# A change to a kernel

A Trainium2 kernel in raw Bass. Each change is traced through the code before it is run; then its result is given, and at the end why.

## The inputs

From the reference program:

~~~python
D_MODEL = 1024
BATCH = 1
SEQ = 256
DEPTH = 2
N_META = 16
GRID_W = 64
GLA_HEADS = 4
GLA_DK = 64
GLA_DV = 128
GLA_KEY = GLA_HEADS * GLA_DK
GLA_VAL = GLA_HEADS * GLA_DV
GLA_RANK = 16
GLA_TAU = 16.0
CHUNK = 64
ATT_HEADS = 8
ATT_KV_HEADS = 2
HEAD_DIM = 64
ATT_Q = ATT_HEADS * HEAD_DIM
ATT_KV = ATT_KV_HEADS * HEAD_DIM
Q_BLOCK = 128
ROPE_THETA = 10000.0
D_FF = 2816
EPS = 1e-6
IN_SIZES = (GLA_KEY, GLA_KEY, GLA_VAL, GLA_VAL, GLA_RANK, GLA_RANK,
            ATT_Q, ATT_KV, ATT_KV, D_MODEL, D_MODEL)
D_IN = sum(IN_SIZES)
SPLIT_POINTS = tuple(int(s) for s in np.cumsum(IN_SIZES)[:-1])
N_MIXERS = 2
N_CONV_LAYERS = (DEPTH + N_MIXERS - 1) // N_MIXERS
N_ATTN_LAYERS = DEPTH // N_MIXERS
CONV_WIDTH = 3
N_HEADS = 16
KV_LATENT = 128
N_IDX_HEADS = 8
IDX_DIM = 64
TOPK_MAX = 256
ATTN_IN_WIDTH = N_HEADS * KV_LATENT + KV_LATENT + N_IDX_HEADS * IDX_DIM + IDX_DIM + N_IDX_HEADS
N_BUCKETS = 32
MAX_DISTANCE = 128
N_GROUPS = 8
EXPERTS_PER_GROUP = 8
LN_EPS = 1e-5
def setup_inputs(seed=0):
    out = dict(first_inputs(seed))
    for name, value in second_inputs(seed + 1).items():
        if name != "x":
            out[name + "_2"] = value
    return out
def setup_inputs(seed=0):
    import zlib
    import numpy as np
    out = dict(_drawn_inputs(seed))
    spreads = {}
    factors = {'gla_gn': 3.408,
     'q_norm': 8.0,
     'k_norm': 8.0,
     'b_merge': 7.234,
     'kv_norm_g_2': 8.0,
     'kidx_ln_g_2': 6.977,
     'kidx_ln_b_2': 8.0,
     'router_bg_2': 8.0,
     'router_be_2': 8.0}
    for name, (base, spread) in spreads.items():
        noise = np.random.default_rng([zlib.crc32(name.encode()), seed]).standard_normal(out[name].shape)
        drawn = base * np.exp(spread * noise) if base else spread * noise
        out[name] = __import__('jax').numpy.asarray(drawn.astype(out[name].dtype))
    for name, factor in factors.items():
        out[name] = (out[name] * factor).astype(out[name].dtype)
    return out
~~~

## The kernel

This version passes the check below. Parts that the changes do not touch are left out, as marked.

~~~python
from contextlib import ExitStack
import numpy as np
import concourse.bass as bass
from concourse import mybir
ALU = mybir.AluOpType
ACT = mybir.ActivationFunctionType
AX = mybir.AxisListType
F32 = mybir.dt.float32
F32R = mybir.dt.float32r
I32 = mybir.dt.int32
P = 128
D = 1024
KD = D // P
SEQ, META = 256, 16
# ... lines 15 to 35 left out
HIGHS, CHUNK = 3, 1408
class Layout:
    def __init__(self):
        self.at, self.n = {}, 0
    def add(self, name, n):
        self.at[name] = (self.n, n)
        self.n += n
    def __call__(self, buf, name, rows=P):
        a, n = self.at[name]
        return buf[0:rows, a:a + n]
def const_layout():
    c = Layout()
    for name, n in (("mean_d", 128), ("eps_rms", 1), ("eps_ln", 1), ("ident", 128), ("ones", 128), ("mean128", 128),
                    ("mean64", 128), ("swap", 128), ("before", 128), ("sum4", 32), ("low", 64), ("high", 64),
# ... lines 50 to 54 left out
def small_layout():
    s = Layout()
    for name, n in (("gains", 48), ("final", 8), ("gla_b", 8), ("gla_gn", 8), ("qn", 2), ("kn", 2),
                    ("bmerge", 32), ("convk", 24), ("kvg", 1), ("kig", 1), ("kib", 1), ("rb", 144),
                    ("ln1g", 16), ("ln1b", 16), ("ln2g", 16), ("ln2b", 16), ("rel", COPIES * NH2), ("gla_w", 512)):
        s.add(name, n)
    return s
def constants():
    c = const_layout()
    out = np.zeros((P, c.n), np.float32)
    def put(name, v):
        a, n = c.at[name]
# ... lines 67 to 81 left out
    put("before", p[:, None] < p[None])
# ... lines 83 to 124 left out
class Steps:
    def __init__(self, eng, own):
        self.eng, self.own, self.sent, self.seen, self.last = eng, own, {}, {}, None
    def done(self, ins, sem=None):
        sem = sem or self.own
        self.sent[sem] = self.sent.get(sem, 0) + 1
        ins.then_inc(sem, 1)
        self.last = (sem, self.sent[sem])
    def settle(self):
        self.eng.wait_ge(*self.last)
    def need(self, sem, k=1):
        self.seen[sem] = self.seen.get(sem, 0) + k
        self.eng.wait_ge(sem, self.seen[sem])
def weight_plan(w):
# ... lines 139 to 142 left out
    def cols(label, src, ranges):
        def view(buf):
            n = sum(b - a for a, b in ranges)
            v = buf[:, 0:KD * n].rearrange("p (k n) -> p k n", k=KD)
            at, out = 0, []
            for a, b in ranges:
                out.append((v[:, :, at:at + b - a], rows(src, a, b)))
                at += b - a
# ... lines 151 to 252 left out
GATE_BANKS, WOVEN_BANK = (5, 6), 7
# ... lines 254 to 257 left out
def build_model(nc, w, cst_dram, small_dram, h0_dram, table_dram, out_dram):
    CL, SL = const_layout(), small_layout()
    with ExitStack() as ctx:
# ... lines 261 to 270 left out
        def sem(name):
            return ctx.enter_context(nc.semaphore(name))
        CST, SM = sb("CST", [P, CL.n]), sb("SM", [P, SL.n])
        H = sb("H", [P, KD, T])
        XN = sb("XN", [P, KD, T], twin=True)
        SQ = sb("SQ", [P, KD, T], twin=True)
        RS = sb("RS", [P, T])
        RW = sb("RW", [P, KD, 72])
        IDS = sb("IDS", [1, MORE + 1], I32)
        RING_B = [sb(f"wring{i}", [P, SLOT], twin=True) for i in range(RING)]
        RING_B.append(sb("wring3", [P, HIGHS * CHUNK], twin=True))
        ARENA = sb("ARENA", [P, ARENA_N], twin=True)
        bank = [ctx.enter_context(nc.psum_tensor(f"bank{i}", [P, 512], F32)) for i in range(8)]
        X2, R2 = H[:, :, 0:SEQ], XN[:, :, 0:SEQ]
        def const(name, rows=P):
            return CL(CST, name, rows)
        def small(name, rows=P):
            return SL(SM, name, rows)
        class Arena:
            def __init__(self, start=0):
                self.n = start
            def __call__(self, *shape):
                n = int(np.prod(shape))
                v = ARENA[:, self.n:self.n + n]
                self.n += n
                assert self.n <= ARENA_N, self.n
                names = "abcd"[:len(shape)]
                kw = {names[i]: shape[i] for i in range(1, len(shape))}
                return v.rearrange(f"p ({' '.join(names)}) -> p {' '.join(names)}", **kw) if kw else v
        bank_full = {e: [sem(f"bank{b}_full_{e}") for b in range(8)] for e in ("act", "dve")}
        bank_free = {e: [sem(f"bank{b}_free_{e}") for b in range(8)] for e in ("act", "dve")}
        act_step, dve_step = sem("act_step"), sem("dve_step")
        w_ready = [sem(f"w_ready{i}") for i in range(RING)]
        half_used = sem("half_sum_done")
# ... lines 305 to 311 stand in the diff
        rw_ready = sem("router_weights_ready")
        h_tile = sem("h_tile")
        sum_tile = sem("sum_tile")
        x_tile = sem("x_tile")
        sq_ready = sem("sq_ready")
        std_ready = sem("std_ready")
        xn_ready = sem("xn_ready")
        gate_scaled, silu_ready = sem("gate_scaled"), sem("silu_ready")
        hid_ready = sem("hid_ready")
        a2d, a2p = sem("act_result_for_dve"), sem("act_result_for_pe")
        d2a, d2p = sem("dve_result_for_act"), sem("dve_result_for_pe")
        rows_done = sem("products_from_other_rows_done")
        pv_done = sem("values_product_done")
        gla_ready = sem("decayed_keys_ready")
        heads_ready = sem("scaled_heads_ready")
        y_sum, y_high, y_ready = sem("merged_sum_ready"), sem("merged_high_ready"), sem("merged_ready")
        tbl_w, tbl_r = sem("bias_table_written"), sem("bias_table_read")
        ids_ready = sem("ids_ready")
        M = []
        for l in range(2):
            M.append(MoeSignals(
                w13=[sem(f"moe{l}_w13_ready{i}") for i in range(GROUP)],
                w2=[sem(f"moe{l}_w2_ready{i}") for i in range(GROUP)],
                **{k: sem(f"moe{l}_{name}") for k, name in (
                    ("sel", "select_ready"), ("g_full", "gather_full"), ("xg", "gathered"), ("up", "up_full"),
                    ("hs", "up_copied"), ("t", "turned"), ("sg", "silu_ready"), ("ht", "hidden_ready"),
                    ("y", "down_full"), ("ys", "down_copied"), ("put", "put_ready"), ("added", "added"),
                    ("ps", "put_step"), ("ss", "select_step"))}))
        stored = sem("stored")
        plan = weight_plan(w)
        where, count, owner, n = {}, [0] * RING, [None] * RING, 0
        for label, view in plan:
# ... lines 344 to 353 left out
        def chunk_views(c):
            label, k, n, view = chunks[c]
            at = c % HIGHS * CHUNK
            high = RING_B[RING][:, at:at + k * n].rearrange("p (k n) -> p k n", k=k)
# ... lines 358 to 413 left out
        def _(pe):
# ... lines 415 to 419 left out
            def products(b, reader, freer, groups):
                claim(b)
                for g in groups:
                    if g is None:
                        st.done(ins, rows_done)
                        st.settle()
# ... lines 426 to 443 left out
            def used(label):
                last_use[label] = st.last
            progress = {"chunk": 0}
            def split_sum(o, tiles, start=True, stop=True, before=None, cols=slice(0, P), again=False):
# ... lines 448 to 452 left out
                for k, (xh, xl) in enumerate(tiles):
                    if before:
                        before(k)
# ... lines 456 to 460 left out
            def chunk_done(ins, s):
                st.done(ins, s)
                chunk_use[progress["chunk"] - 1] = st.last
                last_use[chunks[progress["chunk"] - 1][0]] = st.last
# ... lines 465 to 485 left out
            def layer_norm(b):
                claim(b)
                for k in range(KD):
                    st.need(sum_tile)
                    ins = nc.tensor.matmul(bank[b][:, 0:SEQ], const("mean_d"), R2[:, k, :], start=(k == 0),
                                           stop=(k == KD - 1))
                st.done(ins, bank_full["dve"][b])
                held[b] = "dve"
                column_means(b + 1, "mean_d", rows(SQ, SEQ), "act")
            def ffn(l, j):
                n = SEQ if (l, j) == (1, 1) else T
                tiles = pairs(SQ, XN, KD, n)
                for f in range(NF):
# ... lines 499 to 501 left out
                    ins = split_sum(bank[pair][:, 0:n], tiles, before=(lambda k: st.need(xn_ready)) if f == 0 else None)
# ... lines 503 to 512 left out
                for c in range(4):
                    for h in range(2):
                        for dt in range(2):
# ... lines 516 to 518 left out
                            ins = split_sum(bank[b][:, 0:n], tiles[h * 11:h * 11 + 11], start=(h == 0), stop=(h == 1),
                                            before=(lambda f: st.need(hid_ready)) if (c, dt) == (0, 0) else None)
# ... lines 521 to 543 left out
            def mixer(l):
# ... lines 545 to 564 left out
                for i in range(4):
                    d, tile = i // 2, i % 2
                    products(4 + i, "dve", "dve",
                             [[(bank[4 + i][:, 0:T],
                                small("gla_w")[32 * d:32 * d + 16, l * 256 + tile * P:l * 256 + tile * P + P],
# ... lines 570 to 626 left out
                def chunk_scores(d):
                    g = []
                    for h in (0, 2, 1, 3):
# ... lines 630 to 632 left out
                        for t in range(2):
                            for c in range(2):
                                at = t * P + c * 64
                                g.append([(WB[64 * c:64 * c + 64, (2 * h + t) * 64:(2 * h + t) * 64 + 64],
                                           KI[hp:hp + 64, d, h // 2, at:at + 64], QD[hp:hp + 64, d, h // 2, at:at + 64])])
# ... lines 638 to 659 left out
                def head_out(h, r0):
# ... lines 661 to 664 left out
                    for c in range(4):
                        rc, t, at = 64 * (c % 2), c // 2, c * 64
                        o = WB[:, at:at + 64]
                        by_row[rc].append((o, VA[rc:rc + 64, t, h * P:h * P + P], ATT[rc:rc + 64, 2 * h + t, :]))
                        by_row[hp].append((o, ST[hp:hp + 64, 0, c, tile], QD[hp:hp + 64, 0, h // 2, at:at + 64]))
                        if c < 3:
                            by_row[hp].append((o, ST[hp:hp + 64, 1, 2 - c, tile], QD[hp:hp + 64, 1, h // 2, at:at + 64]))
# ... lines 672 to 680 left out
                    if r0 == 0:
                        st.done(ins, rows_done)
                        lower_rows[h] = st.last
# ... lines 684 to 732 left out
                for k in range(KD):
                    b = 4 + k % 4
                    claim(b)
                    chunk_done(split_sum(bank[b][:, 0:T], tiles, before=(lambda i: st.need(y_ready)) if k == 0 else None),
                               bank_full["dve"][b])
                    held[b] = "dve"
            def gated_products(kk, tiles, before=None):
                for i in range(2):
                    b = 2 + 2 * (kk % 2) + i
                    claim(b)
                    chunk_done(split_sum(bank[b][:, 0:T], tiles, before=before if i == 0 else None,
                                         cols=slice(i * P, i * P + P), again=(i == 1)), bank_full["dve"][b])
                    held[b] = "dve"
            def bias_rows():
# ... lines 747 to 749 left out
                products(2, "act", "act", [[(bank[2][:, 0:ROW], small("rel", 32), const("onehot", 32))]])
            def convolution():
                st.need(x_tile, KD)
# ... lines 753 to 759 left out
            def attention():
                v = cols_of(("d_idx",), 200)
                xs = rows(X2, SEQ)
                claim(0)
                for k, x in enumerate(xs):
                    st.need(x_tile)
# ... lines 766 to 771 left out
                products(2, "dve", "dve",
                         [[(bank[2][:, 8 * t:8 * t + 8], X2[:, k, t * P:(t + 1) * P], v[:, k, 192:200])
# ... lines 774 to 846 left out
            def experts(l):
# ... lines 848 to 850 left out
                for k in range(KD):
                    st.need(x_tile)
                    for t, b in ((0, 0), (1, 3)):
                        ins = nc.tensor.matmul(bank[b][:, 0:72], X2[:, k, t * P:(t + 1) * P], RW[:, k, :],
# ... lines 855 to 858 left out
                for q in range(4):
                    turns(4 + q, "act", "act",
                          [(bank[4 + q][:, kk * P:(kk + 1) * P],
                            X2[:, (q % 2) * 4 + kk, q // 2 * P:(q // 2 + 1) * P]) for kk in range(4)])
                st.need(d2p)
                B = bank[1]
                products(1, "dve", "dve",
                         [[(B[:, 0:64], const("before"), MA[:, 2, 0, :])],
                          [(B[:, 64:128], const("ones"), MA[:, 2, 0, :]), (B[:, 64:128], const("before"), MA[:, 2, 1, :])],
# ... lines 868 to 906 left out
                def put(b, u, first, last):
                    pe.wait_ge(m.ys, b + 1)
                    pe.wait_ge(m.put, b + 1)
                    for t in range(2):
                        for dh in range(2):
                            ins = nc.tensor.matmul(bank[2 * t + dh][:, :], PUT[64 * dh:64 * dh + 64, u % 2, t * P:(t + 1) * P],
                                                   YS[64 * dh:64 * dh + 64, :], start=first, stop=last,
# ... lines 914 to 962 left out
            layer_norm(0)
            experts(0)
            layer_norm(0)
            attention()
            layer_norm(4)
            experts(1)
            layer_norm(0)
        @block.scalar
        def _(act):
            st = Steps(act, act_step)
            A = nc.scalar.activation
            def mark(s):
                st.settle()
                st.done(act.nop(), s)
            def copy(out, b, view, s=None):
                st.need(bank_full["act"][b])
                st.done(A(out, view, ACT.Copy), s or bank_free["act"][b])
            progress = {"chunk": 0}
            def high_part():
                c = progress["chunk"]
                progress["chunk"] += 1
                s, ready, _ = where[chunks[c][0]]
                if c == 0:
                    act.wait_ge(first_gate, 16)
                else:
                    act.wait_ge(w_ready[s], ready)
                if c >= HIGHS:
                    act.wait_ge(*chunk_use[c - HIGHS])
                w_, high = chunk_views(c)
                st.done(A(rounded(high), w_, ACT.Copy), wh_ready)
            def square(k):
                st.need(h_tile)
                st.done(A(SQ[:, k, :], H[:, k, :], ACT.Square), sq_ready)
            def gained_high(k, at):
                st.done(A(rounded(SQ[:, k, :]), H[:, k, :], ACT.Copy, scale=small("gains")[:, at + k:at + k + 1]), xh_ready)
            def square_aside(k):
                st.done(A(HSQ[:, k, :], H[:, k, :], ACT.Square), sq_ready)
            def warm(func):
                at = int(func == ACT.Sqrt)
                st.done(A(WARM[:, at:at + 1], const("eps_rms"), func))
            def split_input(x, n=T):
                for k in range(KD):
                    st.need(x_made)
                    st.done(A(rounded(SQ[:, k, 0:n]), x[:, k, 0:n], ACT.Copy), xh_ready)
            def deviation(out, b, eps, n, s):
                st.need(bank_full["act"][b])
# ... lines 1009 to 1019 stand in the diff
                    act.wait_ge(h_loaded, 16)
                    for k in range(KD):
                        gained_high(k, 0)
                    for _ in range(HIGHS):
                        high_part()
                    for k in range(KD):
                        square_aside(k)
                rms_norm(n)
                warm(ACT.Silu)
                for f in range(NF):
                    if f >= 2:
                        st.need(hid_ready)
                    if f == 0:
                        high_part()
                    st.need(gate_scaled)
                    st.done(A(bank[6 + f % 2][:, 0:n], SG[:, f % 2, 0:n], ACT.Silu), silu_ready)
                    high_part()
                    if f > 0:
                        high_part()
                if first:
                    copy(BROW, 2, bank[2][:, 0:ROW])
                st.need(hid_ready, 2)
                for j in range(15):
                    if j < 13 or dense_next:
                        high_part()
                    if j >= 3 and (j - 1) % 4 >= 2:
                        k = (j - 1) // 4 * 2 + (j - 1) % 4 - 2
                        if next_gain is None:
                            square(k)
                        else:
                            st.need(h_tile)
                            gained_high(k, next_gain)
# ... lines 1052 to 1074 left out
            def gate_tile(l, g):
                b, at = GATE_BANKS[g % 2], l * 16 + g
                st.need(bank_full["act"][b])
                st.done(A((GA, GB)[g // 8][:, g % 8, :], bank[b][:, 0:T], ACT.Tanh, scale=0.5,
                          bias=small("bmerge")[:, at:at + 1]), bank_free["act"][b])
            def mixer(l):
# ... lines 1081 to 1101 left out
                st.settle()
                st.done(A(EL, EL, ACT.Exp, scale=-1.0))
                st.settle()
                st.done(A(EL, EL, ACT.Ln, bias=const("one")[:, 0:1]), a2d)
# ... lines 1106 to 1111 left out
                A(KI[:, 0], BC[:, 0:2, :], ACT.Exp, scale=-1.0)
                A(QD[:, 1], GT[:, 2:4, :], ACT.Exp)
                A(KI[:, 1], GT[:, 2:4, :], ACT.Exp, scale=-1.0)
# ... lines 1115 to 1122 left out
                for n in range(STEPS + 1):
                    if n < len(units):
# ... lines 1125 to 1127 left out
                        st.done(A(PR[0:nt, n % 3, :], bank[n % 2][0:nt, 0:T], ACT.Exp,
                                  bias=ST1[0:nt, n % 8, 0:1], accum_out=ST1[0:nt, n % 8, 1:2]), a2d)
                    if 2 <= n < STEPS and units[n - 2][1] == 2 and units[n - 2][0] % 2 == 1:
# ... lines 1131 to 1135 left out
                        mark(o_made)
# ... lines 1137 to 1139 left out
                    if n - 1 in OUT_STEPS:
                        h = OUT_STEPS.index(n - 1)
                        st.need(bank_full["act"][WOVEN_BANK])
                        st.done(A(OSQ[:, h, :], bank[WOVEN_BANK][:, 0:T], ACT.Square), sq_ready)
                        squared[l, h] = st.last
                    if n in (22, 23, 24):
                        high_part()
                st.need(bank_full["act"][0])
                st.done(A(OSTD, bank[0][:, 0:T], ACT.Sqrt, bias=const("eps_rms")), a2d)
                mark(bank_free["act"][0])
                for i in range(15):
                    if 4 <= i < 8:
                        for k in (2 * i - 8, 2 * i - 7):
                            st.need(y_sum)
                            st.done(A(rounded(GAH[:, k, :]), bank[2 + k % 4][:, 0:T], ACT.Copy), y_high)
                    high_part()
                    if i > KD:
                        st.need(h_tile)
                        gained_high(i - KD - 1, (3 * l + 2) * KD)
                        square_aside(i - KD - 1)
                last_tiles(True, (3 * l + 2) * KD)
            def convolution():
                split_input(H, SEQ)
                for k in range(KD):
                    b = 3 * (k % 2) + 1
                    st.need(bank_full["act"][b])
                    if k >= 2:
                        st.need(d2a)
                    st.done(A(CV_C[:, k % 2, :], bank[b][:, 0:SEQ], ACT.Copy), bank_free["act"][b])
                    mark(a2d)
                    for _ in range(3):
                        high_part()
                st.need(d2a, 2)
# ... lines 1173 to 1179 stand in the diff
                for m in range(4):
                    copy(QI[:, m, :], 3 + m, bank[3 + m][:, 0:SEQ])
                st.need(d2a)
                st.done(A(LG2[:, 1, :], KX, ACT.Square), a2p)
                deviation(LG2[:, 0, :], 0, "eps_rms", SEQ, a2d)
                deviation(LG2[:, 1, :], 1, "eps_ln", SEQ, a2d)
                copy(CKT, 2, bank[2][:, 0:SEQ].rearrange("p (a b) -> p a b", a=2))
                for _ in range(HIGHS):
                    high_part()
                for m in range(8):
                    copy(Q2[:, m, :], 3 + m % 4, bank[3 + m % 4][:, 0:SEQ])
                    high_part()
                for n in range(16):
                    ns = P * (n // 8 + 1)
                    st.need(bank_full["act"][n % 2])
                    st.done(A(RL[:, n % 2, 0:ns], bank[n % 2][:, 0:ns], ACT.Relu, scale=0.125), a2d)
                for m in range(8, 16):
                    copy(Q2[:, m, :], 3 + m % 4, bank[3 + m % 4][:, 0:SEQ])
                    high_part()
                units = [(h, t) for h in range(NH2) for t in range(2)]
                for n in range(len(units) + 3):
                    if n < len(units):
                        h, t = units[n]
                        ns = P * (t + 1)
                        st.need(d2a)
                        st.done(A(PR2[:, n % 3, 0:ns], LG2[:, n % 2, 0:ns], ACT.Exp,
                                  scale=-1.0, bias=ST2[:, n % 8, 1:2], accum_out=ST2[:, n % 8, 2:3]), a2d)
                    if 2 <= n < len(units) + 2:
                        m, t = n - 2, units[n - 2][1]
                        copy(PT2[:, m % 2, 0:t + 1, :], 2 + m % 2,
                             bank[2 + m % 2][:, 0:P * (t + 1)].rearrange("p (a b) -> p a b", b=P), a2p)
                    if n >= 3 and units[n - 3][1] == 1:
# ... lines 1212 to 1216 left out
                        mark(o_made)
                for _ in range(13):
                    high_part()
            def experts(l):
# ... lines 1221 to 1225 left out
                    st.done(A(x, x, ACT.Exp), a2d)
                UP, TURN, DOWN = bank[4], bank[5], bank[6]
                m = M[l]
                def rows_out(b):
                    act.wait_ge(m.y, b + 1)
                    atleast(act, m.added, b)
                    A(YS[:, :], DOWN[:, :], ACT.Copy).then_inc(m.ys, 1)
                def group(i):
                    peeled = isinstance(i, int)
                    for u in range(GROUP):
                        b = GROUP * i + u
                        act.wait_ge(m.up, b + 1)
                        atleast(act, m.t, b)
                        A(HS[:, :], UP[:, :], ACT.Copy).then_inc(m.hs, 1)
                        if peeled and u == 0:
                            for q, r in ((0, 3), (1, 0)):
                                copy(ROWS[:, 2 * q:2 * q + 2, :], r, bank[r][:, :].rearrange("p (a b) -> p a b", a=2))
                            mark(a2d)
                        else:
                            rows_out(b - 1)
                        act.wait_ge(m.t, b + 1)
                        atleast(act, m.ht, b)
                        A(SGM[:, :], TURN[:, 0:64], ACT.Silu).then_inc(m.sg, 1)
                group(0)
                rows_out(GROUP * own_and_more(act, l, group) - 1)
                for b in range(4):
                    copy(YT[:, b // 2, b % 2 * 512:b % 2 * 512 + 512], b, bank[b][:, :])
            act.wait_ge(norm_loaded, 32)
            for l in range(2):
                ffn(first=(l == 0))
                mixer(l)
# ... lines 1257 to 1269 stand in the diff
            v = nc.vector
            TT, TS, STT = v.tensor_tensor, v.tensor_scalar, v.scalar_tensor_tensor
            def mark(s):
                st.settle()
                st.done(dve.nop(), s)
            def then(ins, s=None):
                st.done(ins, s)
                st.settle()
            def bcast(x, n):
                return x.unsqueeze(1).to_broadcast([x.shape[0], n, x.shape[1]])
            def inner(x, n):
                return x.unsqueeze(2).to_broadcast([x.shape[0], x.shape[1], n])
            def normed_and_split(gain, at, out, s, n=T):
                st.need(std_ready)
                then(v.reciprocal(RS[:, 0:n], RS[:, 0:n]))
                for k in range(KD + 1):
                    if k < KD:
                        st.done(STT(out[:, k, 0:n], H[:, k, 0:n], small(gain)[:, at + k:at + k + 1], RS[:, 0:n],
                                    ALU.mult, ALU.mult), x_made)
                    if k > 0:
                        st.need(xh_ready)
                        st.done(TT(rounded(XN[:, k - 1, 0:n]), out[:, k - 1, 0:n], part(SQ[:, k - 1, 0:n]),
                                   ALU.subtract), s)
            def normed(gain, at, out, s, n=T):
                st.need(std_ready)
                then(v.reciprocal(RS[:, 0:n], RS[:, 0:n]))
# ... lines 1296 to 1318 stand in the diff
                mark(bank_free["dve"][b])
            def gained_low(k, at):
                st.need(xh_ready)
                st.done(STT(rounded(XN[:, k, :]), H[:, k, :], small("gains")[:, at + k:at + k + 1],
                            part(SQ[:, k, :]), ALU.mult, ALU.subtract), xn_ready)
            def ffn(l, j):
                if (l, j) == (0, 0):
                    for k in range(KD):
                        gained_low(k, 0)
                n = SEQ if (l, j) == (1, 1) else T
                st.need(std_ready)
                then(v.reciprocal(RS[:, 0:n], RS[:, 0:n]))
                for f in range(NF):
                    pair = 2 * ((f + 1) % 2)
                    st.need(bank_full["dve"][pair])
                    st.done(TT(SG[:, f % 2, 0:n], bank[pair][:, 0:n], RS[:, 0:n], ALU.mult), gate_scaled)
                    st.need(silu_ready)
                    then(TT(SSR[:, f % 2, 0:n], bank[6 + f % 2][:, 0:n], RS[:, 0:n], ALU.mult))
                    st.need(bank_full["dve"][pair + 1])
                    st.done(TT(HID[:, f, 0:n], SSR[:, f % 2, 0:n], bank[pair + 1][:, 0:n], ALU.mult))
                    then(TT(rounded(HIDH[:, f, 0:n]), SSR[:, f % 2, 0:n], bank[pair + 1][:, 0:n], ALU.mult),
                         bank_free["dve"][pair + 1])
                    st.done(TT(rounded(HID[:, f, 0:n]), HID[:, f, 0:n], part(HIDH[:, f, 0:n]), ALU.subtract), hid_ready)
                for c in range(4):
                    for dt in range(2):
                        b, k = (4 if c % 2 == 0 else 0) + dt, 2 * c + dt
                        st.need(bank_full["dve"][b])
                        st.done(STT(H[:, k, 0:n], bank[b][:, 0:n], 0.5, H[:, k, 0:n], ALU.mult, ALU.add), h_tile)
                        mark(bank_free["dve"][b])
                        if (l, j) == (0, 1):
                            gained_low(k, 3 * KD)
            def mixer(l):
# ... lines 1351 to 1354 left out
                if l == 0:
                    then(TS(small("bmerge"), small("bmerge"), 0.5, None, ALU.mult))
# ... lines 1357 to 1362 left out
                for i in range(4):
                    st.need(bank_full["dve"][4 + i])
                    st.done(TS(GT[:, i, :], bank[4 + i][:, 0:T], small("gla_b")[:, l * 4 + i:l * 4 + i + 1], None,
                               ALU.add), bank_free["dve"][4 + i])
                st.settle()
                st.done(TS(BC, GT, 0.0, None, ALU.min), d2a)
                for i in range(5):
                    st.need(a2d)
                    then(v.reciprocal(S2[:, i, :], S2[:, i, :]))
                    g = small("qn" if i < 4 else "kn")[:, l:l + 1]
                    st.done(STT(XR[:, i, :], QB[:, i, :], g, S2[:, i, :], ALU.mult, ALU.mult), d2p)
                st.settle()
# ... lines 1375 to 1382 left out
                then(TS(GT, GT, 1.0 / 16.0, None, ALU.mult))
                for i in range(4):
                    st.done(v.tensor_tensor_scan(BC[:, i, :], const("restart"), GT[:, i, :], 0.0, ALU.mult, ALU.add))
                st.settle()
# ... lines 1387 to 1402 left out
                for n in range(len(units) + 2):
# ... lines 1404 to 1408 left out
                    if 1 <= n <= len(units):
# ... lines 1410 to 1413 left out
                        st.done(TS(PR[0:nt, m % 3, :], PR[0:nt, m % 3, :], ST1[0:nt, s, 2:3], None, ALU.mult), d2p)
# ... lines 1415 to 1441 left out
                    if n - 1 in STATE_STEPS:
# ... lines 1443 to 1445 left out
                        for q in range(2):
# ... lines 1447 to 1457 left out
                            st.settle()
# ... lines 1459 to 1470 left out
                def head_scaled(h):
                    b = (6, 7, 0, 1)[h]
                    g = small("gla_gn")[:, l * 4 + h:l * 4 + h + 1]
# ... lines 1474 to 1482 left out
                for k in range(KD + 1):
# ... lines 1484 to 1487 left out
                        st.done(TT(bank[b][:, 0:T], bank[b][:, 0:T], GB[:, k, :], ALU.add), y_sum)
                    if k > 0:
                        b = 2 + (k - 1) % 4
                        st.need(y_high)
                        st.done(TT(rounded(GA[:, k - 1, :]), bank[b][:, 0:T], part(GAH[:, k - 1, :]), ALU.subtract),
                                y_ready)
                        mark(bank_free["dve"][b])
                for k in range(KD):
                    b = 4 + k % 4
                    st.need(bank_full["dve"][b])
                    st.done(STT(H[:, k, :], bank[b][:, 0:T], 0.5, H[:, k, :], ALU.mult, ALU.add), h_tile)
                    mark(bank_free["dve"][b])
                    gained_low(k, (3 * l + 2) * KD)
            def convolution():
                st.done(v.memset(CV_U[:, :, 0:2], 0.0))
                for k in range(KD):
                    u, o, t0 = CV_U[:, k % 2, :], CV_V[:, k, :], CV_T[:, k % 2, :]
                    b = 3 * (k % 2)
                    w_ = [small("convk")[:, j * KD + k:j * KD + k + 1] for j in range(3)]
                    st.need(a2d)
                    st.need(bank_full["dve"][b + 2])
                    then(TT(u[:, 2:SEQ + 2], CV_C[:, k % 2, :], bank[b + 2][:, 0:SEQ], ALU.mult),
                         bank_free["dve"][b + 2])
                    mark(d2a)
                    then(TS(t0, u[:, 0:SEQ], w_[0], None, ALU.mult))
                    then(STT(t0, u[:, 1:SEQ + 1], w_[1], t0, ALU.mult, ALU.add))
                    then(STT(t0, u[:, 2:SEQ + 2], w_[2], t0, ALU.mult, ALU.add))
                    st.need(bank_full["dve"][b])
                    st.done(TT(o, t0, bank[b][:, 0:SEQ], ALU.mult))
                    then(TT(rounded(CV_H[:, k, :]), t0, bank[b][:, 0:SEQ], ALU.mult), bank_free["dve"][b])
                    st.done(TT(rounded(o), o, part(CV_H[:, k, :]), ALU.subtract), d2p)
# ... lines 1519 to 1525 stand in the diff
                st.need(bank_full["dve"][1])
                st.done(v.tensor_copy(KX, bank[1][:, 0:SEQ]), d2p)
                mark(bank_free["dve"][1])
                st.need(bank_full["dve"][2])
                st.done(TS(WI, bank[2][:, 0:16].rearrange("p (a b) -> p a b", a=2), 8.0 ** -0.5, None, ALU.mult),
                        bank_free["dve"][2])
                st.need(bank_full["dve"][7])
                st.done(TT(KX, KX, bank[7][:, 0:SEQ], ALU.subtract), d2a)
                mark(bank_free["dve"][7])
                st.need(a2d)
                then(v.reciprocal(LG2[:, 0, :], LG2[:, 0, :]))
                st.done(STT(CKN, CK, small("kvg"), LG2[:, 0, :], ALU.mult, ALU.mult), d2p)
                st.need(a2d)
                then(v.reciprocal(LG2[:, 1, :], LG2[:, 1, :]))
                then(TT(KN2, KX, LG2[:, 1, :], ALU.mult))
                st.done(TS(KN2, KN2, small("kig"), small("kib"), ALU.mult, ALU.add), d2p)
                for n in range(16):
                    t, h = n // 8, n % 8
                    ns = P * (t + 1)
                    sc = SC[:, t, 0:ns]
                    acc = const("future").rearrange("p (a b) -> p a b", a=2)[:, t, 0:ns] if h == 0 else sc
                    st.need(a2d)
                    then(STT(sc, RL[:, n % 2, 0:ns], WI[:, t, h:h + 1], acc, ALU.mult, ALU.add),
                         bank_free["dve"][n % 2])
                for t in range(2):
                    ns = P * (t + 1)
                    sc, wk = SC[:, t, 0:ns], WK[:, t, 0:ns]
                    for r in range(TOPK // 8):
                        src = sc if r == 0 else wk
                        then(v.max(M8, src))
                        then(v.match_replace(wk, M8, src, LOWEST))
# ... lines 1557 to 1559 left out
                    then(TS(m, m, -BIG, BIG, ALU.mult, ALU.add))
                dve.wait_ge(tbl_r, 16 * 8)
                units = [(h, t) for h in range(NH2) for t in range(2)]
                for n in range(len(units) + 1):
                    if n < len(units):
# ... lines 1565 to 1570 left out
                        biased = st.last
                    if n >= 1:
# ... lines 1573 to 1576 left out
                        inverse = st.last
                    if n < len(units):
                        dve.wait_ge(*biased)
                        st.done(v.tensor_tensor_reduce(out=lg, in0=lg, in1=MSK[:, t, 0:ns], scale=1.0,
                                                       scalar=-LOWEST, op0=ALU.add, op1=ALU.min,
                                                       accum_out=ST2[:, s, 1:2]), d2a)
                    if n >= 1:
                        dve.wait_ge(*inverse)
                        st.done(TS(PR2[:, m % 3, 0:ms], PR2[:, m % 3, 0:ms], ST2[:, r, 3:4], None, ALU.mult), d2p)
# ... lines 1586 to 1593 left out
            def experts(l):
                rb = small("rb")[:, l * 72:l * 72 + 72]
# ... lines 1596 to 1604 left out
                st.settle()
# ... lines 1606 to 1633 left out
                mark(bank_free["dve"][1])
# ... lines 1635 to 1640 left out
                def payments():
# ... lines 1642 to 1645 left out
                    then(TS(pay1, exv, 1.0, None, ALU.add))
# ... lines 1647 to 1649 left out
                def rows_of_slots():
                    for i in range(8):
                        x = (slots[:, 0:2], slots[:, 2:4], pay1, pay2)[i // 2][:, i % 2, :]
                        st.done(TS(DG[:, i, :], const("ident"), x, None, ALU.mult), d2p if i == 7 else None)
                    then(TT(CNT[:, 3, :], CNT[:, 1, :], const("ident")[:, 0:64], ALU.mult))
                    then(v.tensor_reduce(CNT[:, 4, 0:1], CNT[:, 3, :], AX.X, ALU.add))
                    st.done(TS(CMB[0:64, :], const("blocks", 64), CNT[0:64, 4, 0:1], None, ALU.is_ge), d2p)
                    then(TS(CNT[:, 4, 4:8], const("groups"), CNT[:, 1, NE - 1:NE], None, ALU.is_lt))
                    then(v.tensor_reduce(CNT[:, 4, 8:9], CNT[:, 4, 4:8], AX.X, ALU.add))
                    for u in range(GROUP):
                        then(TS(PC[:, u:u + 1], const("row32"), float(SLOTS * u), None, ALU.add))
                    st.need(bank_full["dve"][2])
                    st.done(TS(IDS[0:1, 0:MORE], bank[2][0:1, 0:MORE], float(NE - 1), None, ALU.min))
                    st.done(v.tensor_copy(IDS[0:1, MORE:MORE + 1], CNT[0:1, 4, 8:9]), ids_ready)
                    st.settle()
                    mark(bank_free["dve"][2])
                    st.need(a2d)
                def select(i, done_before):
                    atleast(dve, m.ss, done_before)
                    atleast(dve, m.g_full, 2 * i)
                    for t in range(2):
                        TS(GS[:, t, :], const("iota"), SLC[:, t:t + 1], None, ALU.is_equal).then_inc(m.ss, 1)
# ... lines 1672 to 1676 left out
                    TS(SLC, SLC, float(-GROUP * SLOTS), None, ALU.add).then_inc(m.ss, 1)
                select(0, 0)
                payments()
                def group(i):
# ... lines 1681 to 1683 left out
                        if half == 0:
                            atleast(dve, m.up, GROUP * i)
                        src = bank[6] if first and half == 1 else GATHER
                        v.tensor_copy(XG[:, 4 * half:4 * half + 4, :],
                                      src[:, :].rearrange("p (a b) -> p a b", a=4)).then_inc(m.xg, 1)
                    if first:
                        rows_of_slots()
                    select(i + 1, 3 + 4 * i)
                    for u in range(GROUP):
                        b = GROUP * i + u
                        atleast(dve, m.added, b - 1)
                        o = PUT[:, u % 2, :]
                        STT(o, ROWS[:, 0, :], PC[:, u:u + 1], ROWS[:, 2, :], ALU.is_equal, ALU.mult).then_inc(m.ps, 1)
                        atleast(dve, m.put, b)
                        STT(PUT2, ROWS[:, 1, :], PC[:, u:u + 1], ROWS[:, 3, :], ALU.is_equal, ALU.mult).then_inc(m.ps, 1)
                        dve.wait_ge(m.ps, 2 * b + 2)
                        TT(o, o, PUT2, ALU.add).then_inc(m.put, 1)
                        dve.wait_ge(m.sg, b + 1)
                        atleast(dve, m.y, b)
                        TT(HT, SGM, TURN[:, 64:128], ALU.mult).then_inc(m.ht, 1)
                    dve.wait_ge(m.put, GROUP * i + GROUP)
                    TS(PC, PC, float(GROUP * SLOTS), None, ALU.add).then_inc(m.ss, 1)
                group(0)
                own_and_more(dve, l, group)
                for k in range(KD):
                    sum_from(4 + k % 4, k)
            dve.wait_ge(h_loaded, 16)
            dve.wait_ge(norm_loaded, 32)
            for l in range(2):
                ffn(l, 0)
                mixer(l)
# ... lines 1715 to 1729 stand in the diff
            def low_parts(first, n):
                for c in range(first, first + n):
                    low, high = chunk_views(c)
                    pool.wait_ge(wh_ready, c + 1)
                    st.done(nc.gpsimd.tensor_tensor(rounded(low), low, part(high), ALU.subtract), wl_ready)
            n_q, n_out = (len([c for c in chunks if c[0][0] == kind]) for kind in ("d_q", "d_out"))
            at = len(chunks) - n_q - n_out
            def low_outputs(o, high, n, first=0):
                for h in range(first, n):
                    st.need(o_made)
                    st.done(nc.gpsimd.tensor_tensor(rounded(o[:, h, :]), o[:, h, :], part(high[:, h, :]),
                                                    ALU.subtract), xl_ready)
            done = 0
            for l in range(2):
                n_ffn = len([c for c in chunks if c[0][0] in ("up", "down") and c[0][1:3] == (l, 0)])
                low_parts(done, n_ffn)
                low_outputs(BT, BTH, 3)
                low_parts(done + n_ffn, HIGHS)
                low_outputs(BT, BTH, 4, 3)
                n_mixer = len([c for c in chunks if c[0][0] in ("pa", "pb", "out") and c[0][1] == l])
                low_parts(done + n_ffn + HIGHS, n_mixer + n_ffn - HIGHS)
                done += 2 * n_ffn + n_mixer
            low_parts(done, at - done)
            pool.wait_ge(tbl_w, 16 * COPIES)
            pool.wait_ge(x_tile, x_at["attention"])
            for h in range(0, NH2, 4):
                for t, dst in ((0, BIAS0), (1, BIAS1)):
                    n = P * (t + 1)
                    src = table_dram[h:h + 4, 0:P * (PITCH - 1)].rearrange("h (p x) -> p h x", x=PITCH - 1)
                    pool.dma_start(dst[:, h:h + 4, :], src[:, :, 255 - P * t:255 - P * t + n]).then_inc(tbl_r, 16)
            st.need(xa_ready)
            st.done(nc.gpsimd.tensor_tensor(rounded(R2), X2, part(SQ[:, :, 0:SEQ]), ALU.subtract), xl_ready)
            low_parts(at, n_q + HIGHS)
            low_outputs(O2, O2H, NH2)
            low_parts(at + n_q + HIGHS, n_out - HIGHS)
        @block.sync
        def _(sp):
# ... lines 1767 to 1786 left out
            for label, view in plan:
                s, _, before = where[label]
                if view is None:
# ... lines 1790 to 1796 left out
                    first = before
# ... lines 1798 to 1813 left out
                if before is not None:
                    sp.wait_ge(*last_use[before])
# ... lines 1816 to 1821 left out
            for k in range(0, KD, 2):
                sp.wait_ge(x_tile, x_at["end"] - KD + k + 2)
                sp.dma_start(out_dram[:, k:k + 2], X2[:, k:k + 2]).then_inc(stored, 16)
# ... lines 1825 to 1827 left out
def pack_smalls(x):
    s = small_layout()
    out = np.zeros((P, s.n), np.float32)
    def put(name, v):
        a, n = s.at[name]
# ... lines 1833 to 1850 left out
    for name in ("ln1g", "ln1b", "ln2g", "ln2b"):
        put(name, tiles(x[f"{name[:3]}_{name[3]}_2"]))
    put("rel", np.tile(x["rel_bias_2"], (1, COPIES)))
    a, _ = s.at["gla_w"]
# ... lines 1855 to 1874 left out
~~~

## The check

Each version is built for the chip and then run in the instruction-level simulator with its race detector on. The run must end, and the outputs must be finite and agree with the reference within bounds. A version can fail by a data race, a semaphore race, a deadlock, NaN or inf, wrong values, a read of memory that it has not written, or a refusal by the build. The simulator fills memory that was never written with NaN and refuses most reads of bytes that still belong to an earlier tile.

## Change 1, to the kernel above

~~~diff
--- before.py
+++ after.py
@@ -305,7 +305,8 @@
         wh_ready, wl_ready = sem("weights_high_ready"), sem("weights_low_ready")
         x_made, xh_ready, xl_ready = sem("split_input_ready"), sem("input_high_ready"), sem("input_low_ready")
         xa_ready, o_made = sem("attention_input_high_ready"), sem("head_output_ready")
-        x_at = {}
+        x_at = {"attention": 3 * KD, "end": 5 * KD}
+        x_scaled = sem("scaled_tile")
         h_loaded, norm_loaded, small_loaded = sem("h_loaded"), sem("norm_constants_loaded"), sem("smalls_loaded")
         first_gate = sem("first_gate_weights_loaded")
         cst_loaded = sem("constants_loaded")
@@ -1009,11 +1010,16 @@
                 st.done(A(out, bank[b][:, 0:n], ACT.Sqrt, bias=const(eps)), s)
             def rms_norm(n=T):
                 deviation(RS[:, 0:n], 7, "eps_rms", n, std_ready)
-            def layer_norm(b):
+            def layer_norm(b, gain, bias, i):
                 for k in range(KD):
                     st.need(d2a)
                     st.done(A(SQ[:, k, 0:SEQ], R2[:, k, :], ACT.Square), sq_ready)
                 deviation(RS[:, 0:SEQ], b + 1, "eps_ln", SEQ, std_ready)
+                for k in range(KD):
+                    at = i * KD + k
+                    st.need(x_scaled)
+                    st.done(A(X2[:, k, :], R2[:, k, :], ACT.Identity, scale=small(gain)[:, at:at + 1],
+                              bias=small(bias)[:, at:at + 1]), x_tile)
             def ffn(first=False, dense_next=False, next_gain=None, n=T):
                 if first:
                     warm(ACT.Sqrt)
@@ -1173,7 +1179,7 @@
                 for _ in range(5):
                     high_part()
             def attention():
-                st.need(x_made)
+                st.settle()
                 st.done(A(rounded(SQ[:, :, 0:SEQ]), X2, ACT.Copy), xa_ready)
                 st.need(d2a)
                 st.done(A(LG2[:, 0, :], CK, ACT.Square), a2p)
@@ -1257,13 +1263,13 @@
                 ffn(dense_next=True, next_gain=3 * KD if l == 0 else None, n=T if l == 0 else SEQ)
             rms_norm(SEQ)
             convolution()
-            layer_norm(0)
+            layer_norm(0, "ln1g", "ln1b", 0)
             experts(0)
-            layer_norm(0)
+            layer_norm(0, "ln2g", "ln2b", 0)
             attention()
-            layer_norm(4)
+            layer_norm(4, "ln1g", "ln1b", 1)
             experts(1)
-            layer_norm(0)
+            layer_norm(0, "ln2g", "ln2b", 1)
         @block.vector
         def _(dve):
             st = Steps(dve, dve_step)
@@ -1296,23 +1302,15 @@
                 for k in range(KD):
                     st.done(STT(out[:, k, 0:n], H[:, k, 0:n], small(gain)[:, at + k:at + k + 1], RS[:, 0:n],
                                 ALU.mult, ALU.mult), s)
-            def layer_norm(b, gain, bias, i):
+            def layer_norm(b):
                 st.need(bank_full["dve"][b])
                 for k in range(KD):
                     st.done(TT(R2[:, k, :], R2[:, k, :], bank[b][:, 0:SEQ], ALU.subtract), d2a)
                 mark(bank_free["dve"][b])
                 st.need(std_ready)
                 then(v.reciprocal(RS[:, 0:SEQ], RS[:, 0:SEQ]))
-                for k in range(KD + 1):
-                    if k < KD:
-                        st.done(TT(R2[:, k, :], R2[:, k, :], RS[:, 0:SEQ], ALU.mult))
-                        scaled = st.last
-                    if k > 0:
-                        at = i * KD + k - 1
-                        dve.wait_ge(*before)
-                        st.done(TS(X2[:, k - 1, :], R2[:, k - 1, :], small(gain)[:, at:at + 1],
-                                   small(bias)[:, at:at + 1], ALU.mult, ALU.add), x_tile)
-                    before = scaled
+                for k in range(KD):
+                    st.done(TT(R2[:, k, :], R2[:, k, :], RS[:, 0:SEQ], ALU.mult), x_scaled)
             def sum_from(b, k):
                 st.need(bank_full["dve"][b])
                 st.done(STT(R2[:, k, :], X2[:, k, :], ALPHA, bank[b][:, 0:SEQ], ALU.mult, ALU.add), sum_tile)
@@ -1519,7 +1517,6 @@
                 for k in range(KD):
                     sum_from(6 + k % 2, k)
             def attention():
-                mark(x_made)
                 st.need(bank_full["dve"][0])
                 st.done(v.tensor_copy(CK, bank[0][:, 0:SEQ]), d2a)
                 mark(bank_free["dve"][0])
@@ -1715,15 +1712,13 @@
                 ffn(l, 1)
             normed_and_split("final", 0, H, x_tile, SEQ)
             convolution()
-            layer_norm(0, "ln1g", "ln1b", 0)
+            layer_norm(0)
             experts(0)
-            layer_norm(0, "ln2g", "ln2b", 0)
-            x_at["attention"] = st.sent[x_tile]
+            layer_norm(0)
             attention()
-            layer_norm(4, "ln1g", "ln1b", 1)
+            layer_norm(4)
             experts(1)
-            layer_norm(0, "ln2g", "ln2b", 1)
-            x_at["end"] = st.sent[x_tile]
+            layer_norm(0)
         @block.gpsimd
         def _(pool):
             st = Steps(pool, None)
~~~

### Trace

1. The hunks in order.
 - Semaphores: `x_at` becomes the literal `{"attention": 3 * KD, "end": 5 * KD}`, that is 24 and 40. A new semaphore `x_scaled` is made.
 - Scalar `layer_norm(b, gain, bias, i)`: gains eight Identity activations R2[k] -> X2[k], each after `st.need(x_scaled)` and each incrementing `x_tile`.
 - Scalar `attention`: `st.need(x_made)` becomes `st.settle()`, ahead of the copy of all of X2 into SQ.
 - Scalar calls: they now pass gains ln1/ln2 and index 0/1.
 - Vector `layer_norm(b)`: keeps the subtract, the reciprocal and the multiply by RS, which now increments `x_scaled`. The `TS` affine is gone, and `dve.wait_ge(*before)` goes with it.
 - Vector `attention`: `mark(x_made)` goes.
 - Vector calls: arguments dropped, and the `x_at` assignments removed.

2. Constants. In the old code vector sent `x_tile` 8 times in `normed_and_split("final", 0, H, x_tile, SEQ)` and 8 times per layer norm. After the second norm that makes 8+8+8 = 24, and at the end 8+32 = 40. The literals match. Sync waits for 40-8+k+2 = 34, 36, 38, 40, which the last norm's scalar increments reach. This closes.

3. Does `x_tile` now have two producers that can mix? Vector gives 1..8 (final norm). PE's convolution does `st.need(x_tile, KD)` and waits for 8. Its products fill the banks that `sum_from` waits for, `sum_tile` follows, then PE's means, scalar's squares, `std_ready`, and only then `x_scaled`. Scalar's first `x_tile` increment waits for `x_scaled` >= 1. So 9..40 all come from scalar, strictly after vector's 8. PE in `experts(0)` waits for 9, 10, ... 16, each met by one scalar tile. Closed for the `need` users.

4. New activation operands: out X2[:, k, :] is [128, 256] fp32 in SBUF, in is R2[k] in SBUF, and scale and bias are [128, 1] columns of SM at `at = i*8+k`, largest 15 of 16. The Trainium skill (ScalarE) gives func(scale*in + bias) with per-partition pointer operands. With Identity this is the old mult-then-add. SM was already read by scalar in `gained_high`. Legal.

5. Can scalar read R2[k] before vector's multiply? Trip k=0: vector's `TT(... ALU.mult), x_scaled` gives 1 and scalar waits for 1. Trip 4: 5 and 5. Last trip: 8 and 8. The next norm uses 9..16, since `seen` accumulates. Four norms give 32 sent and 32 awaited. Closed.

6. Can vector's multiply overwrite R2[k] while scalar still squares it? Vector waits for `std_ready`, set by `deviation` after the bank of squared means is full. PE consumed every `sq_ready` for that. Closed by `st.need(std_ready)`.

7. X2 overwritten by scalar: the earlier readers are PE's products and vector's `sum_from(b, k)`. `sum_from` writes R2[k] and signals `sum_tile`. PE waits for all eight of them before it signals the mean bank full, and everything up to `x_scaled` comes after that. Closed.
 Next reads of X2 by vector: `sum_from` in `experts` waits for `bank_full["dve"]`, filled by PE after PE waited for all eight `x_tile`. The same wait covers R2 being rewritten while scalar's Identity reads it. Closed.

8. Vector's attention without `mark(x_made)`: the next line is `st.need(bank_full["dve"][0])`, and the copy reads a bank. Nothing there depends on a settled X2. The scalar `need(x_made)` went too, so the counts stay level (`split_input` consumes the remaining eight). Closed.

9. Scalar `attention` now reads
 `st.settle()`
 `st.done(A(rounded(SQ[:, :, 0:SEQ]), X2, ACT.Copy), xa_ready)`.
 X2 was written by scalar itself immediately before, in `layer_norm(0, "ln2g", "ln2b", 0)`. What does `settle` wait for? It does `self.eng.wait_ge(*self.last)`, and `done` sets `self.last = (sem, self.sent[sem])`, where `sent` is private to this engine's `Steps`. Scalar's `sent[x_tile]`: first norm 1..8, second norm 9..16. So `last = (x_tile, 16)`.
 The real value of `x_tile`: vector's 8 from the final norm, plus scalar's 8 from the first norm, is already 16 before the second norm starts. PE in `experts(0)` had waited for exactly that. The second norm moves it from 16 to 24. To cover all eight tiles the wait would have to be for 24; it is for 16.

10. Is something else holding the copy back? The second norm's last wait is `st.need(x_scaled)` for 16, which concerns vector's multiply, not scalar's own writes. After it come the Identity of k=7, the stale wait, and the copy of X2[:, 0..7]. No wait between them sees any of the second norm's `x_tile` increments. The ScalarE queue is FIFO in issue, but that is not completion. The Trainium skill (VectorE's DRAIN warning) says same-engine read-after-write without a semaphore is not safe, and reports a ScalarE accumulator output read stale as the next op's scale. The Identity writes of X2 and the Copy's read of X2 are therefore unordered. `EL` with `st.settle()` between each of its activations shows the kernel treating this engine the same way.

11. Do other settles share the miscount? Vector's own `x_tile` sends are the first 8 only, starting from zero, so its count is right there. Afterwards its last becomes `x_scaled`, sent by vector alone. On scalar, in `experts`, the lines before `A(x, x, ACT.Exp)` are left out, so no finding rests on them. Pool waits for `x_tile` 24 and `xa_ready`, so its write to R2 and read of X2 are covered. PE in `attention` needs 17..24 one by one, correct.

12. Does the stale wait hang or break a semaphore rule? It is already met, so no deadlock. The increments that meet 16 are uniquely ordered (step 3), so a semaphore race is less apt than the data race.

13. Weighing: counts, operands, WAR orders and the cross-engine hand-over all close. One fault remains and holds on every schedule. Scalar's `settle` compares a per-engine count of 16 with a shared semaphore that has an offset of 8 from vector, so the copy into SQ reads X2 tiles whose writes nothing has confirmed. The forecast is that the race detector reports the read of X2 in `attention` against the Identity writes of the second layer norm.

Verdict before the run: it fails with a data race (chance of passing: 5 in 100).

### Result

The version failed with a data race.

~~~text
RaceCondition: Single-core race (core 0)
READ(H) without proper synchronization with prior op WRITE(H) which is Activation instruction #942, but this READ is only synchronized with Activation instructions through #941.
Prior Instruction I-14834 : ACT Activation wait:S[scaled_tile]>=9 out=[dt.float32@H_set:[[2176, 128], [1, 256]]] in=[dt.float32@XN_set:[[2176, 128], [1, 256]], dt.float32@SM_set+327:[[983, 128], [1, 1]], dt.float32@SM_set+311:[[983, 128], [1, 1]], 0] func=ActivationFunctionType.Identity  update:S[x_tile]++1
Current Instruction I-14850 : ACT Activation wait:S[x_tile]>=16 out=[dt.float32r@SQ_rounded_set:[[2176, 128], [272, 8], [1, 256]]] in=[dt.float32@H_set:[[2176, 128], [272, 8], [1, 256]], 0, 1, 0] func=ActivationFunctionType.Copy  update:S[attention_input_high_ready]++1
  Fil
~~~

## Trying a fix

Step 9 found this: I-14850 is the copy waiting for `x_tile` >= 16, and #942, I-14834, is the second norm's first Identity, past the confirmed #941. The wait must count vector's eight too: 24, `x_at["attention"]`. No other printed settle follows an `x_tile` send.

~~~diff
--- before.py
+++ after.py
@@ -1180,5 +1180,5 @@
                     high_part()
             def attention():
-                st.settle()
+                act.wait_ge(x_tile, x_at["attention"])
                 st.done(A(rounded(SQ[:, :, 0:SEQ]), X2, ACT.Copy), xa_ready)
                 st.need(d2a)
~~~

Vector's 8 and scalar's 16 increments make 24, so the copy starts only after all eight Identity writes of the second norm. No deadlock follows, since all 24 precede the wait and the next increment comes after it. The remaining risk is a fault this race hid, in left-out lines that run after the copy. The printed orders all close, so a pass is likelier. Chance of passing: 86 in 100.

The patched version passed the check.

The run confirms that the wait for `x_at["attention"]`, 24, removes the race, with the rest of the change kept. It does not show chip behaviour, since the patched version was not run on a chip. The patch cures the fault and gives up no overlap that was safe: the copy reads all eight tiles. The forecast's hidden fault was a guess at left-out lines; no such fault appeared, and no printed place needs mending.

## Why change 1 failed

A read on the engine that wrote the data needs a wait or an explicit drain that covers the write. That rule comes from the message, and the Trainium skill's VectorE page agrees.

Before the change vector sent every `x_tile`, so the `st.settle()` inside `mark(x_made)` waited for a true 24.

Harm on a chip is unclear: that page measured stale adjacent reads, but this Copy reaches tile 7, the last one written, only after 1,792 elements, a distance that those measurements do not cover.

The trace in hindsight. The forecast before the first run was right. Step 9 decided it, with step 10 naming the pair. Steps 3, 6 and 7 lean partly on left-out PE lines (the convolution's products, `column_means`, the expert products). The patched version keeps every other changed line and passes the check, which supports those orders, the constants 24 and 40 of step 2 and the operands of step 4. Step 10 cites measurements of adjacent dependent reads, which do not show that this longer Copy would read stale data on a chip. Step 7's list of the earlier readers of X2 is incomplete: scalar's copy and Pool's subtraction in `attention` read it too, before the third norm overwrites it. Pool waits for `xa_ready`, but the PE lines that would wait for `xl_ready` there are left out, so only the passing run supports that order.

To carry over. When a change makes a second engine increment a semaphore, recompute each wait whose value comes from one engine's own send count: a helper such as `settle` then waits too low by whatever the other engine sent before the counted increments.
